# A change to a kernel

A Trainium2 kernel in raw Bass. Each change is traced through the code before it is run; then its result is given, and at the end why.

## The inputs

From the reference program:

~~~python
D_MODEL = 1024
BATCH = 1
SEQ = 256
DEPTH = 1
MIX_WIDTH = D_MODEL
MLSTM_WIDTH = MIX_WIDTH // 2
MLSTM_HEADS = 4
MLSTM_HEAD_DIM = MLSTM_WIDTH // MLSTM_HEADS
MLSTM_CHUNK = 128
MLSTM_M_INIT = -1e30
HYENA_WIDTH = MIX_WIDTH - MLSTM_WIDTH
HYENA_GROUPS = 4
HYENA_GROUP_DIM = HYENA_WIDTH // HYENA_GROUPS
HYENA_ORDER = 2
HYENA_DIRS = 2
HYENA_BANDS = 16
HYENA_EMB_DIM = 1 + 2 * HYENA_BANDS
HYENA_FILTER_HIDDEN = 64
HYENA_WINDOW_SHIFT = 0.05
HYENA_SLOW_DECAY = -math.log(1e-2) / 1.5
HYENA_FAST_DECAY = -math.log(1e-2) / 0.3
SHORT_CONV = 3
N_GATE_COLS = 4 * MLSTM_HEADS
PROJ_COLS = 4 * MLSTM_WIDTH + N_GATE_COLS + (HYENA_ORDER + 1) * HYENA_WIDTH
N_EXPERTS = 16
EC_CAPACITY_FACTOR = 2
EXPERT_FF = 2 * D_MODEL
RMS_EPS = 1e-6
DEPTH_2 = 2
CTX_LEN = 256
GRID_W = 64
HEAD_DIM = 64
NA_HEADS = 6
NA_WIN_ROWS = 8
NA_WIN_COLS = 16
GLA_HEADS = 4
GLA_DK = 32
GLA_DV = 64
GLA_RANK = 16
GLA_GATE_NORM = 16.0
GLA_CHUNK = 64
GQA_Q_HEADS = 6
GQA_KV_HEADS = 2
Q_BLOCK = 128
def setup_inputs(seed=0):
    out = dict(first_inputs(seed))
    for name, value in second_inputs(seed + 1).items():
        if name != "x":
            out[name + "_2"] = value
    return out
def setup_inputs(seed=0):
    import zlib
    import numpy as np
    out = dict(_drawn_inputs(seed))
    spreads = {}
    factors = {'g_mix': 4.938,
     'conv_qk_b': 23.071,
     'mlstm_norm_g': 8.0,
     'hy_freq': 3.54,
     'hyena_norm_g': 5.263,
     'g_ffn': 3.836,
     'g_final': 3.102,
     'ctx_2': 4.089,
     'b_ada_2': 5.517,
     'na_rpb_2': 64.0,
     'gla_wa2_2': 6.03,
     'gla_ba_2': 57.158,
     'gla_norm_w_2': 8.0,
     'gqa_qnorm_w_2': 8.0,
     'gqa_knorm_w_2': 8.0}
    for name, (base, spread) in spreads.items():
        noise = np.random.default_rng([zlib.crc32(name.encode()), seed]).standard_normal(out[name].shape)
        drawn = base * np.exp(spread * noise) if base else spread * noise
        out[name] = jnp.asarray(drawn.astype(out[name].dtype))
    for name, factor in factors.items():
        out[name] = (out[name] * factor).astype(out[name].dtype)
    return out
~~~

## The kernel

This version passes the check below. Parts that the changes do not touch are left out, as marked.

~~~python
from contextlib import ExitStack
import concourse.bass as bass
from concourse import mybir
import numpy as np
ALU = mybir.AluOpType
ACT = mybir.ActivationFunctionType
AX = mybir.AxisListType
F32 = mybir.dt.float32
P = 128
D = 1024
KD = D // P
T = 256
TT = T // P
W = 512
# ... lines 15 to 23 left out
LANES = 8
# ... lines 25 to 123 left out
def build(nc, I, out):
    ctx = ExitStack()
    with ctx:
        def sb(name, shape):
            return ctx.enter_context(nc.sbuf_tensor(name, shape, F32))
        def sem(name):
            return ctx.enter_context(nc.semaphore(name))
# ... lines 131 to 134 left out
        ring = sb("ring", [P, RING])
        par = sb("par", [P, n_cols])
        tab = sb("tab", [P, n_tab])
        XC = sb("XC", [P, KD, 2 * T])
# ... lines 139 to 161 left out
        def KS(o, which, n, k=1):
# ... lines 163 to 180 left out
        T1 = at(23600, 8 * T)
# ... lines 182 to 203 left out
        cpad = at(28324, KD, 32)
# ... lines 205 to 221 left out
        T2 = at(23600, 8 * T)
# ... lines 223 to 272 left out
        w_sum = [[at(9216 + 1024 * i, 4, T) for i in range(3)], [tabs(800, 4, T), tabs(1824, 4, T), XC[:, 0:4, T:2 * T]]]
# ... lines 274 to 285 left out
        def open_bank(pe, name, banks=ALL_BANKS):
            assert name not in place, name
            n = turn_of[banks] = turn_of.get(banks, -1) + 1
            b = banks[n % len(banks)]
            use = uses[b]
            uses[b] += 1
            place[name] = (b, use)
            if use:
                pe.wait_ge(free[b], use)
            return ps[b]
        def close_bank(ins, name):
            ins.then_inc(full[place[name][0]], 1)
        def read_bank(eng, name):
            b, use = place[name]
            eng.wait_ge(full[b], use + 1)
            return ps[b]
# ... lines 302 to 306 left out
            def step(ins, sem=None, frees=None):
                if frees is not None:
                    b, use = place[frees]
                    sem, value = free[b], use + 1
                else:
                    sem = sem or own
                    value = count(sem)
                ins.then_inc(sem, 1)
                eng.wait_ge(sem, value)
            def tell(sem):
                count(sem)
                eng.sem_inc(sem, 1)
# ... lines 319 to 326 left out
        landed = [sem(f"landed{i}") for i in range(LANES)]
# ... lines 328 to 358 left out
        (u_ready, lr_ready, zb_ready, abs_ready, log_ready, sums_ready, gsq_ready, gsqrt_ready,
         groot_ready, nm_ready, pe_ready, pn_ready, pt_ready, res_ready,
         mu_ready, cen_ready, csq_ready, lroot_ready, xhat_ready, sga_ready, hj_ready) = (
# ... lines 362 to 368 stand in the diff
        raw_cols, raw_ready = sem("raw_columns_ready"), sem("raw_operand_ready")
        raw_gate = sem("raw_gate_ready")
        late_used = sem("modulation_rows_added")
# ... lines 372 to 377 left out
        w_ada, w_in, w_out = I["w_ada"][0], I["w_in"][0], I["w_out"][0]
        def ada_slot(w, j):
            return w.rearrange("(k p) n -> p k n", p=P)[:, 2 * (j % 4):2 * (j % 4) + 2, 2048 * (j // 4):2048 * (j // 4) + 2048]
        column = {"q": 0, "k": 512, "v": 1024, "o": 1536, "x1": 2064, "x2": 2576, "z": 3088}
        ada_tiles = [(f"ada{j}", ada_slot(w_ada, j)) for j in range(12)]
        ada_tiles += [(f"ada{l}_{j}", ada_slot(I["w_ada_2"][l], j)) for l in range(2) for j in range((12, 4)[l])]
        stream, at_tile = ada_tiles[:4], 10
        for n, count in (("z", 0), ("x1", 0), ("q", 0), ("x2", 1), ("v", 1), ("o", 3), ("k", 4)):
            stream += [(n, cols(w_in, column[n], 512))] + ada_tiles[at_tile:at_tile + count]
            at_tile += count
        stream += [(f"out{j}", cols(w_out, 512 * j, 512)) for j in range(2)] + ada_tiles[at_tile:]
# ... lines 389 to 398 left out
        def row_before(i):
            return max([j for j in range(i) if row_buffer[j] == row_buffer[i]], default=None)
        n_before = len(stream)
        GROUPS = NE // 4
# ... lines 403 to 417 stand in the diff
            if st == C:
                part = slots[l]
            return lambda *names: [(f"{n}{'xc'[st]}{l}", part[n]) for n in names]
        slots, start = [{}, {}], 0
        for l, name, _, _, w, _, kt in context_blocks():
            slots[l][name] = I["context_weights"][start:start + P * kt * w].rearrange("(p k n) -> p k n", p=P, k=kt)
            start += P * kt * w
        c0, c1 = second(0, C), second(1, C)
        def two_parts(part, stage, name):
            return [(f"{stage}_a", part(name + "a")), (stage, part(name + "b"))]
        def four_parts(part, first, second, name):
            return [(stage, part(name + h)) for stage, h in zip((f"{first}_a", first, f"{second}_a", second), "abcd")]
# ... lines 430 to 439 left out
        CTX_STAGES += [(f"fr{j}", c0(f"fr{j}")) for j in range(11)] + [("mean1", []), ("var1", []), ("gates1", c1("gl_lr"))]
# ... lines 441 to 458 left out
        for s, (kind, i) in enumerate(STEPS):
            if kind == "down":
                g = i // 8
                for a in range(2):
                    stream.append((f"down{g}_{2 * (i % 8) + a}", I["w_down_slots"][2 * g + a, i % 8]))
            else:
                e = i // 2
                w = I["w_" + kind][0, e].rearrange("(h p s) n -> p h s n", p=P, s=2)
                stream += [(f"{kind}{e}_{h}", w[:, h]) for h in (2 * (i % 2), 2 * (i % 2) + 1)]
            if s in CTX_AT:
                stream += CTX_STAGES[CTX_AT[s]][1]
        n_moe = len(stream)
        for l in range(2):
            part = second(l, X)
# ... lines 473 to 481 stand in the diff
                if s in CTX_AT:
                    done.append(next(engine))
                    assert done[-1] == CTX_STAGES[CTX_AT[s]][0], (done[-1], CTX_STAGES[CTX_AT[s]])
            return run
        LEVELS = [256, 128, 64, 32, 16, 8, 4, 2, 1]
# ... lines 487 to 490 left out
        dead = {"ada0_9": 5120, "ada0_10": 0, "ada0_11": 16424}
# ... lines 492 to 498 stand in the diff
            landing.append(count[n % LANES])
            size = int(np.prod(src.shape[1:]))
# ... lines 501 to 518 stand in the diff
        def slot(n, src):
            b = int(np.prod(src.shape[2:]))
            if n in early:
                return at(early[n], int(np.prod(src.shape[1:])) // b, b)
            return ring[:, slice(*place_of[n])].rearrange("p (a b) -> p a b", b=b)
        freed = []
        ADA = [[("rows", "ada", j)] for j in range(4)] + [[("turn", "ada", 0)], [("sum", "ada", 1)], [("turn", "ada", 1)], [("sum", "ada", 2)]]
        ADA += [[("rows", "ada", 10)], [("rows", "ada", 11)]]
        ADA_GROUPS = [("ada", j) for j in range(3)] + [("ada0_", j) for j in range(3)] + [("ada1_", 0)]
        for g in range(3, 7):
            name, j = ADA_GROUPS[g]
            ADA += [[("rows", name, 4 * j), ("turn", *ADA_GROUPS[g - 1])]] + [[("rows", name, 4 * j + h)] for h in range(1, 4)]
        ADA += [[("turn", "ada1_", 0)]]
        LATE = {n: name for n, (name, _) in enumerate(stream) if name[:4] == "late"}
        late_sum, late_row = at(24064, 2048), at(26112, W)
# ... lines 534 to 536 left out
        def ada_steps(rows, turn, summed):
            at_step = [0]
            def take_steps(count=1):
                for _ in range(count):
                    for kind, name, j in ADA[at_step[0]]:
                        if kind == "rows":
                            rows(name, j)
                        elif kind == "turn":
                            turn(name, j)
# ... lines 546 to 549 left out
        def pe_second(pe, take, release, release_with, skip):
# ... lines 551 to 557 left out
            def project(item, spec, banks, parts=1, st=None, turn=None, kt=KD, between={}):
                held = {}
                for h in range(parts):
                    w = take(item if parts == 1 else item[:-2] + "abcd"[h] + item[-2:])
                    for name, regions in spec:
                        if h == 0:
                            held[name] = open_bank(pe, name, banks)
                        for r, (rows_, region) in enumerate(regions):
                            last = all(r2[1] <= rows_[0] or rows_[1] <= r2[0] for r2, _ in regions[r + 1:])
                            for kk in range(kt // parts):
                                k = h * (kt // parts) + kk
                                if turn is not None and name == spec[0][0] and r == 0:
                                    pe.wait_ge(u_ready[st], KD * turn + k + 1)
# ... lines 571 to 583 left out
            def rank_and_gate(l, N, banks, turn):
                w = take("gl_g" + N)
                b = open_bank(pe, "gl_lr" + N, banks)
                for k in range(KD):
                    pe.wait_ge(u_ready[X], KD * turn + k + 1)
# ... lines 589 to 684 left out
            def level(n, st, run, N, banks):
                m_ = LEVELS[n]
# ... lines 687 to 755 left out
            def context():
# ... lines 757 to 791 left out
                def turn(n):
# ... lines 793 to 876 left out
            def raw_tile(name, w, c, turn, ks=range(KD)):
                b = ps[place[name][0]] if ks[0] else open_bank(pe, name)
                for k in ks:
                    if turn == 0 and k < 4:
                        pe.wait_ge(y_evac, 2 * GROUPS + k + 1)
                    else:
                        pe.wait_ge(raw_ready, KD * turn + k - 3)
# ... lines 884 to 904 left out
            def late_rows(i):
                pe.wait_ge(late_used, SUMMED + 4 * i)
                b = open_bank(pe, f"late_row{i}")
                for g in range(4):
                    m = mm(b[32 * g:32 * g + 32, :], ones[:, 0:32], late_sum[:, W * g:W * g + W], start=True, stop=True)
                close_bank(m, f"late_row{i}")
            def late_turn(i):
                bank, use = place[f"late_row{i}"]
                pe.wait_ge(free[bank], use + 1)
                b = open_bank(pe, f"late_col{i}")
                for x in range(4):
                    m = mm(b[:, 4 * x:4 * x + 4], late_row[:, P * x:P * x + P], ident[:, 0:P:32], start=True, stop=True)
                close_bank(m, f"late_col{i}")
            def latent(l):
# ... lines 919 to 926 stand in the diff
                        level(n, X, 1 + l, N, GLA_BANKS)
# ... lines 928 to 943 left out
                def out_begun(m_):
                    if m_ == 0:
                        pe.wait_ge(o_ready, 2 * l + 2)
                        held["w"] = take("wo0" + N)
                    b = open_bank(pe, f"wo{m_}_{N}", SCORE_BANKS)
                    for k in range(5):
                        mm(b[:, 0:T], held["w"][:, k, P * m_:P * m_ + P], oT[X][:, k, :], start=(k == 0), stop=False)
# ... lines 951 to 971 left out
                def turn(n):
# ... lines 973 to 1051 left out
                def product(o, tokens_, weights, turn=None):
                    for k in range(4):
                        if turn is not None:
                            pe.wait_ge(u_ready[X], KD * (2 * l + 1) + turn + k + 1)
                        m = mm(o, tokens_[:, k, :], weights[:, k, :], start=(k == 0), stop=(k == 3))
                    return m
                def hidden_turned(j):
                    pe.wait_ge(blocks_made, 2 * order(l, j) + 2)
# ... lines 1060 to 1064 left out
                (U11, U12), (U21, U22) = [[U[:, 4 * k:4 * k + 4, P * t:P * t + P] for k in range(2)] for t in range(2)]
                S1, S2, S3, S4 = tok_sum
                for j in range(1, 11):
                    only = j == 1
                    take(f"fi{j}{N}")
                    (B11, T3), (B21, B22) = weight_blocks(l, j)
# ... lines 1071 to 1104 stand in the diff
                    b = open_bank(pe, f"fo{m_}_{N}")
                    if m_ == 0:
# ... lines 1107 to 1112 left out
                            m = mm(b[:, 0:T], w[:, k, 0:P], HID[:, k, :], start=False, stop=(k == 21))
                        close_bank(m, f"fo{m_}_{N}")
# ... lines 1115 to 1122 stand in the diff
                    raw_queries(1, mean)
                else:
# ... lines 1125 to 1130 left out
        def _(pe):
            mm = nc.tensor.matmul
            taken = [0]
            def take(name):
                n = taken[0]
                assert stream[n][0] == name, (stream[n][0], name)
                taken[0] += 1
                pe.wait_ge(landed[n % LANES], landing[n])
                return slot(n, stream[n][1])
            def skip(name):
                assert stream[taken[0]][0] == name
                taken[0] += 1
                freed.append((late_used, SUMMED + 1 + sum(s is late_used for s, _ in freed)))
            def release(ins):
                ins.then_inc(drained, 1)
                freed.append((drained, 1 + sum(s is drained for s, _ in freed)))
            def release_with(name):
                b, use = place[name]
                freed.append((full[b], use + 1))
# ... lines 1150 to 1185 left out
            def ada_sum(name, g):
                pe.wait_ge(late_used, (0, 8, SUMMED)[g])
# ... lines 1188 to 1721 left out
        def dve_mixers(dve, step, tell):
            v = nc.vector
            tt, ts, stt = v.tensor_tensor, v.tensor_scalar, v.scalar_tensor_tensor
# ... lines 1725 to 1743 left out
            for i in range(2):
# ... lines 1745 to 1747 left out
                bb, fr = hhp[0:64, 1 + i:2 + i], hhp[0:64, 0:1]
# ... lines 1749 to 1972 left out
        def dve_moe(dve, step, tell, ada, context):
            v = nc.vector
            tt, ts, stt = v.tensor_tensor, v.tensor_scalar, v.scalar_tensor_tensor
# ... lines 1976 to 2058 left out
        def act_second(act, step, tell):
            a = nc.scalar.activation
            def evac(name, dst, f=ACT.Copy, o=0, n=2 * T, width=P, frees=True, **kw):
                b = read_bank(act, name)
                src = b[0:width, o:o + n]
                if len(dst.shape) == 3:
                    src = src.rearrange("p (a b) -> p a b", a=dst.shape[1])
                step(a(dst, src, f, **kw), frees=name if frees else None)
# ... lines 2067 to 2165 left out
            def raw_operand(turn, m):
                act.wait_ge(res_ready[X], KD * turn + m + 1)
                if m == 0:
                    act.wait_ge(raw_cols, turn + 1)
# ... lines 2170 to 2179 left out
            def context():
# ... lines 2181 to 2291 left out
                keys_turned(1, N)
                yield "na_v1"
# ... lines 2294 to 2299 stand in the diff
                evac("gl_qk" + N, glqk[:, 0, :], n=T, frees=False, scale=32 ** -0.5)
                evac("gl_qk" + N, glqk[:, 1, :], o=T, n=T)
# ... lines 2302 to 2305 left out
                evac("gl_v" + N, glv)
                for n in range(2, 6):
                    level(n, X, 1 + l)
                evac("ga_q0" + N, gaq[:, 0:2, :])
                upper(X, N)
                evac("ga_q1" + N, gaq[:, 2, :], n=T)
# ... lines 2312 to 2350 left out
                def turned_hidden(j):
                    evac(f"fh{j}_{N}", HID[:, 2 * j:2 * j + 2, :])
                    tell(hj_ready[X])
                for j in range(1, 11):
                    b = read_bank(act, f"f1{j}_{N}")
                    step(a(first_copy, b[:, 0:T], ACT.Copy), p1_copied)
                    if j == 1:
                        for i in range(2):
                            act.wait_ge(raw_gate, 2 * l + i + 1)
                            step(a(rawt[:, i, :], rawt[:, i, :], ACT.Silu, bias=cc[:, i:i + 1]))
# ... lines 2361 to 2372 stand in the diff
                    remodulate(X, l, 1)
# ... lines 2374 to 2377 left out
            def first_modulation():
                root_table()
                for m in range(KD):
                    act.wait_ge(res_ready[X], m + 1)
                    step(a(T1[:, T * m:T * m + T], xT[:, m, :], ACT.Square), csq_ready[X])
# ... lines 2383 to 2394 left out
        def dve_second(dve, step, tell):
            v = nc.vector
            tt, ts, stt = v.tensor_tensor, v.tensor_scalar, v.scalar_tensor_tensor
# ... lines 2398 to 2491 left out
            def ahead_of(st, l, r):
# ... lines 2493 to 2497 left out
                step(ts(AB_[st], bias, ALPHA, None, ALU.mult))
            def raw_columns(l, r):
                ahead_of(X, l, r)
                step(tt(GA, A2[X], pc(f"ln{r + 1}_g_{l}", 0, 8), ALU.mult))
                step(ts(raw[:, :, T], GA, -1.0, None, ALU.mult))
                step(v.tensor_copy(raw[:, :, T + 1], B2[X]), raw_cols)
            def raw_value(name, i, scale, shift=None):
# ... lines 2505 to 2508 left out
                else:
                    step(stt(out=t, in0=shift, scalar=b[:, T:T + 1], in1=b[:, 0:T], op0=ALU.mult, op1=ALU.add))
                    step(tt(t, t, scale, ALU.mult))
                return b, t
            def raw_queries(l, scale, shift=None):
                for i in range(3):
                    b, t = raw_value(f"rq{i}x{l}", i, scale, shift)
                    step(ts(naq[:, i, :], t, b[:, T + 1:T + 2], 0.125, ALU.add, ALU.mult), frees=f"rq{i}x{l}")
# ... lines 2517 to 2520 left out
                    tell(raw_gate)
# ... lines 2522 to 2531 stand in the diff
                    if i == 0:
                        dve.wait_ge(sga_ready[X], 11 * l + 1)
                    step(stt(out=HID[:, i, :], in0=t, scalar=b[:, T + 1:T + 2], in1=rawt[:, i, :], op0=ALU.add, op1=ALU.mult),
                         frees=f"rb{i}{N}")
            def centre(st, l, r):
                dve.wait_ge(mu_ready[st], 2 * l + r + 1)
                for m in range(KD):
                    x = ctx_x[st][:, m, :]
                    step(tt(x, x, mu, ALU.subtract), cen_ready[st])
                if st == C:
                    ahead_of(st, l, r)
            def normed(st, l, r):
# ... lines 2544 to 2546 left out
                for m in range(KD):
# ... lines 2548 to 2551 left out
                    step(stt(out=x, in0=x, scalar=pc(f"ln{r + 1}_g_{l}", m), in1=rs2, op0=ALU.mult, op1=ALU.mult), xhat_ready[st])
            def carried(st, l, r):
                n = 2 * l + r
                for m in range(KD):
# ... lines 2556 to 2575 stand in the diff
                        pc("b_ada_1", 16 * i, 16).rearrange("p (g i) -> p g i", i=4), ALU.add), frees=f"late_col{i}")
            def context():
                N = "c0"
                step(ts(A2[C], mod2[:, 0, 8:16, C], 1.0, None, ALU.add))
# ... lines 2580 to 2665 left out
                for j in range(11):
                    if j == 10:
                        for m in range(KD):
                            residual(C, 0, f"fr{m // 2}_{N}", m, T * (m % 2), 40, m % 2 == 1)
                    yield f"fr{j}"
# ... lines 2671 to 2690 left out
            def latent(l):
                N = f"x{l}"
                if l == 0:
# ... lines 2694 to 2699 stand in the diff
                step(tt(qe, qe, bc(glqk[:, 0, :], 1, 2, T), ALU.mult), qe_ready)
                for n in range(3, 8):
# ... lines 2702 to 2719 left out
                for j in range(NU // 4 + 1):
# ... lines 2721 to 2744 left out
                    if j == 4:
                        step(stt(out=og[X], in0=og[X], scalar=pc(f"gla_norm_{l}"), in1=grt, op0=ALU.mult, op1=ALU.mult))
# ... lines 2747 to 2754 left out
                weight_sums(l, 1)
                normed(X, l, 0)
                (U11, U12), (U21, U22) = [[U[:, 4 * k:4 * k + 4, P * t:P * t + P] for k in range(2)] for t in range(2)]
                S1, S2, S3, S4 = tok_sum
                dve.wait_ge(u_ready[X], KD * (2 * l + 1) + 4)
                step(tt(S3, U11, U21, ALU.subtract), sums_made)
                dve.wait_ge(u_ready[X], KD * (2 * l + 1) + 8)
                step(tt(S1, U21, U22, ALU.add), sums_made)
                step(tt(S2, S1, U11, ALU.subtract), sums_made)
                step(tt(S4, U12, S2, ALU.subtract), sums_made)
                raw_gates(N)
                for j in range(1, 11):
                    n = order(l, j)
                    dve.wait_ge(p1_copied, n + 1)
                    b2, b1 = read_bank(dve, f"f2{j}_{N}"), read_bank(dve, f"f1{j}_{N}")
# ... lines 2770 to 2775 stand in the diff
                    step(tt(blocks[:, 1:4:2, :], bc(with_seventh, 1, 2, T), b3[:].rearrange("p (i t) -> p i t", i=2), ALU.add), blocks_made)
                    step(tt(with_sixth, with_sixth, b3[:, T:2 * T], ALU.add), frees=f"f3{j}_{N}")
                    b4 = read_bank(dve, f"f4{j}_{N}")
                    step(tt(blocks[:, 2, :], with_sixth, b4[:, 0:T], ALU.add), frees=f"f4{j}_{N}")
                    dve.wait_ge(sga_ready[X], 11 * l + j + 1)
                    if j > 1:
# ... lines 2782 to 2800 stand in the diff
                    raw_queries(1, rs2, mu)
                    carried(X, l, 1)
# ... lines 2803 to 2817 left out
        def pool_second(pool, step, tell):
            def levels(st, run, N):
                for n in range(8):
# ... lines 2821 to 2824 left out
                        else:
                            pool.wait_ge(lev_used, 7 * run + n - 1 - (n - 2 > 2))
# ... lines 2827 to 2839 stand in the diff
                pool.wait_ge(s_ww, 32 * (l + 1))
                step(nc.gpsimd.tensor_tensor(WW[:, 1:42, :], WW[:, 1:42, :], bc(tb2("neg_col"), 1, 41, 64), ALU.add), ww_ready)
                for n in range(NU):
                    pool.wait_ge(sums_inverted, NU * l + n + 1)
                    step(nc.gpsimd.tensor_scalar(Pr[n % 8], Pr[n % 8], sm[:, n % 8:n % 8 + 1], None, ALU.mult), pn_ready[X])
                for r in range(2):
# ... lines 2846 to 2853 stand in the diff
            context, first_modulation, latent = act_second(act, step, tell)
            act_moe(act, step, tell, act_mixers(act, step, tell), context)
# ... lines 2856 to 2871 left out
        def _(sp):
            for dst, src in ((hw1[0:33, :], I["hy_w1"][0]), (hfe[0:33, :], I["features"]), (hhp[0:64, 0:3], I["hy_cols"])):
                sp.dma_start(dst, src).then_inc(s_hid, 16)
            for dst, src in ((hw2[0:64, :], I["hy_w2"][0]), (w3[0:64, :], I["hy_w3"][0]), (par[:], I["params"])):
                sp.dma_start(dst, src).then_inc(s_fil, 16)
            def load(n):
# ... lines 2878 to 2883 stand in the diff
            sp.dma_start(xT, I["xT"].rearrange("(k p) t -> p k t", p=P)).then_inc(s_x, 16)
            load(0)
            sp.dma_start(tab[:], I["tables1"]).then_inc(s_load, 16)
            for n in range(1, 4):
                load(n)
            sp.dma_start(bv, I["b_v"].to_broadcast([P, W])).then_inc(s_row, 16)
            sp.dma_start(bg, I["b_gates"].to_broadcast([P, NG])).then_inc(s_row, 16)
            sp.dma_start(wg, I["w_gates"].rearrange("p (k n) -> p k n", k=KD)).then_inc(s_row, 16)
            sp.dma_start(wr, I["w_router"].rearrange("p (k n) -> p k n", k=KD)).then_inc(s_row, 16)
            def load_row(i):
                if i < 2:
                    read_bank(sp, ("filt111", "kim11")[i])
                if row_before(i) is not None:
                    sp.wait_ge(late_used, row_before(i) + 1)
                sp.dma_start(row_place(i), modulation_row(i)).then_inc(row_landed(i)[0], 16)
            rows_behind = {"x1": range(6), "q": range(6, 10), "x2": range(10, 12)}
            for n in range(4, n_before):
                if stream[n][0] == "ada0_9":
                    sp.wait_ge(y_ready, 2)
                if stream[n][0] == "ada0_10":
                    read_bank(sp, "num111")
                if stream[n][0] == "ada0_11":
                    sp.wait_ge(p_ready, 1)
                load(n)
                for i in rows_behind.get(stream[n][0], ()):
                    load_row(i)
            sp.wait_ge(yh_ready, 2)
            sp.dma_start(XC[:, :, T:2 * T], I["ctxT"].rearrange("(k p) t -> p k t", p=P)).then_inc(s_x, 16)
            for n in range(n_before, len(stream)):
                if n == n_before:
                    sp.wait_ge(h_ready, 2)
                    sp.wait_ge(*freed[in_queries])
                if n == n_before + 6:
                    sp.wait_ge(ht_ready, 4)
                if n == n_before + 12:
                    sp.wait_ge(xs_ready, 8)
                    sp.wait_ge(ct_ready, 2)
# ... lines 2921 to 2927 stand in the diff
                    else:
                        sp.wait_ge(o_ready, 3)
                        bank, use = place["late_col2"]
                        sp.wait_ge(free[bank], use + 1)
                    for half in range(2):
                        src_ = bass.AP(I["rpb"].tensor, (l * 42) * P, [[1, 64], [P, 42 - half], [1, 64]])
                        sp.dma_start(WW[64 * half:64 * half + 64, half:42, :], src_).then_inc(s_ww, 16)
                load(n)
            for j in range(4):
                sp.wait_ge(out_ready, 2 * j + 2)
# ... lines 2938 to 2944 stand in the diff
        x = np.tile(np.asarray(x).reshape(-1), reps)
        return x.reshape(-1, P).T
    i = inputs
    b_in = np.asarray(i["b_in"])[0]
    by_tile = lambda w: np.ascontiguousarray(np.pad(w, ((0, 0), (0, 16))).reshape(KD, P, -1).transpose(1, 0, 2).reshape(P, -1))
    a["w_router"] = by_tile(np.asarray(i["w_router"])[0])
    a["w_gates"] = by_tile(np.asarray(i["w_in"])[0][:, 4 * W:4 * W + NG])
# ... lines 2952 to 2954 left out
    c2 = np.stack([c(i["c_2"]), c(i["c_ctx_2"])], -1).reshape(P, 16)
    parts.append(c2)
    two = {"gla_norm": ("gla_norm_w_2", 2), "qnorm": ("gqa_qnorm_w_2", 2), "knorm": ("gqa_knorm_w_2", 2), "gla_ba": ("gla_ba_2", 1)}
    for l in range(2):
        for n, _ in COLS2:
            src, reps = two.get(n, (n + "_2", 1))
            parts.append(c(np.asarray(i[src])[l], reps))
    a["params"] = np.ascontiguousarray(np.concatenate(parts, 1))
    a["tables1"], a["tables2"], a["tables3"] = tables()
    a["features"] = features()
    a["hy_cols"] = np.ascontiguousarray(np.stack([np.asarray(i[n])[0] for n in ("hy_freq", "hy_b1", "hy_b2")], 1))
    a["b_v"] = np.ascontiguousarray(b_in[None, 1024:1536])
    a["b_gates"] = np.ascontiguousarray(b_in[None, 2048:2064])
    rpb = np.asarray(i["na_rpb_2"])[:, :, 4:11, :].reshape(2, 42, 31)
    a["rpb"] = np.ascontiguousarray(np.pad(rpb, ((0, 0), (0, 0), (48, P - 79))))
    w = np.asarray(i["gla_wa2_2"])
    wa = np.stack([np.pad(w[:, d], ((0, 0), (16 * d, 16 - 16 * d), (0, 0))) for d in range(2)], 1)
    a["gla_wa2"] = np.ascontiguousarray(np.tile(wa.transpose(2, 0, 1, 3), (4, 1, 1, 1)))
    blocks = [np.asarray(i[key])[l].reshape(-1, P, np.asarray(i[key]).shape[2])[k:k + kt, :, c0:c0 + w].transpose(1, 0, 2).reshape(-1)
              for l, _, key, c0, w, k, kt in context_blocks()]
    a["context_weights"] = np.concatenate(blocks)
    w = np.asarray(i["w_down"])[0].reshape(NE // 2, 2, FF // 256, P, 2 * D)
# ... lines 2977 to 2982 stand in the diff
    a["ctxT"] = np.ascontiguousarray(np.asarray(i["ctx_2"])[0].T)
    return a
def kernel(**inputs):
# ... lines 2986 to 2994 left out
    return np.ascontiguousarray(r.results[0]["out"].T)[None]
~~~

## The check

Each version is built for the chip and then run in the instruction-level simulator with its race detector on. The run must end, and the outputs must be finite and agree with the reference within bounds. A version can fail by a data race, a semaphore race, a deadlock, NaN or inf, wrong values, a read of memory that it has not written, or a refusal by the build. The simulator fills memory that was never written with NaN and refuses most reads of bytes that still belong to an earlier tile.

## Change 1, to the kernel above

~~~diff
--- before.py
+++ after.py
@@ -362,7 +362,7 @@
             [sem(n + "_x"), sem(n + "_ctx")] for n in names.split())
         ww_ready, sums_inverted = sem("bias_masked"), sem("softmax_sums_inverted")
         six_ready = sem("six_tiles_summed")
-        sums_made, pool_sums = sem("weight_and_token_sums"), sem("weight_sums_by_pool")
+        sums_made = sem("weight_and_token_sums")
         p1_copied, blocks_made = sem("first_product_copied"), sem("gates_joined_and_hidden_by_token")
         gnorm_ready = sem("gqa_normed_x")
         ab_ready = sem("modulation_ready_ctx")
@@ -403,15 +403,13 @@
         UNITS = 8
         def second(l, st):
             wi, wo = I["w_in_2"][l], I["w_out_2"][l]
-            back = I["w_ffn_out_2"][l].rearrange("(k p) n -> p k n", p=P)
             part = {n: cols(wi, a, w) for n, a, w in
                     (("gl_g", 1664, 288), ("gl_lr", 1920, 32), ("gl_qkv", 1152, 512), ("gl_kv", 1280, 384), ("ga_q", 1952, 384),
                      ("ga_kv", 2336, 256), ("na_q", 0, 384), ("na_k", 384, 384), ("na_v", 768, 384))}
             part |= {"ga_k": cols(wi, 2336, P), "nv": I["w_values_2"][l].rearrange("(k p) n -> p k n", p=P)}
             part |= {f"wo{j}": cols(wo, 512 * j, 512) for j in range(2)}
             part |= {f"fi{j}": I["w_ffn_in_slots"][l, j] for j in range(11)}
-            part |= {f"fo{m}": back[:, :, P * m:P * m + P] for m in range(KD)}
-            part |= {f"fr{j}": back[:, 2 * j:2 * j + 2, :] for j in range(11)}
+            part |= {f"fo{m}": I["w_ffn_out_slots"][l, m] for m in range(KD)}
             part |= {n + "ab"[h]: src[:, 4 * h:4 * h + 4] for n, src in list(part.items()) if n[:2] not in ("fi", "fo", "fr") for h in range(2)}
             part |= {n + "abcd"[h]: cols(wi, a, w)[:, 2 * h:2 * h + 2] for n, a, w in
                      (("gl", 1152, 800), ("ga", 1952, 640), ("na_kv", 384, 768)) for h in range(4)}
@@ -473,9 +471,10 @@
             stream += part("na_q", "gl_g", "gl_qkv", "ga_q", "ga_k", "na_k", "nv", "wo0", "wo1")
             for j in range(11):
                 stream += part(f"fi{j}")
-                if l == 0 and 0 < j < 9:
-                    stream.append((f"late{j - 1}", ada_slot(I["w_ada_2"][1], j + 3)))
-            stream += part(*[f"fo{m}" for m in range(KD)])
+            for m in range(KD):
+                stream += part(f"fo{m}")
+                if l == 0:
+                    stream.append((f"late{m}", ada_slot(I["w_ada_2"][1], m + 4)))
         def stages_of(engine):
             done = []
             def run(s):
@@ -492,7 +491,8 @@
         early |= {n: dead[name] for n, (name, _) in enumerate(stream) if name in dead}
         in_queries = [name for name, _ in stream].index("ada0_11")
         landing, count = [], [0] * LANES
-        place_of, after = [], []
+        place_of, after, after_late = [], [], []
+        is_late = [name[:4] == "late" for name, _ in stream]
         top = 0
         for n, (name, src) in enumerate(stream):
             count[n % LANES] += 16
@@ -501,18 +501,21 @@
             if n in early:
                 place_of.append((early[n] + RING, early[n] + RING + size))
                 after.append(n - LANES)
+                after_late.append(-1)
                 continue
             if top + size > RING:
                 top = 0
             over = [m for m in range(n) if place_of[m][0] < top + size and top < place_of[m][1]]
             place_of.append((top, top + size))
-            after.append(max(over + [n - LANES]))
+            over.append(n - LANES)
+            after.append(max([m for m in over if m < 0 or not is_late[m]], default=-1))
+            after_late.append(max([m for m in over if m >= 0 and is_late[m]], default=-1))
             top += size
         fi_slot = {(l, j): n for l in range(2) for j in range(11) for n, (name, _) in enumerate(stream) if name == f"fi{j}x{l}"}
         def order(l, j):
             return 10 * l + j - 1
         def weights_summed(l, j):
-            return 24 * l + (2 if j == 1 else 2 * j + 4)
+            return 44 * l + (4 if j == 1 else 4 * j + 4)
         def weight_blocks(l, j):
             w = slot(fi_slot[l, j], stream[fi_slot[l, j]][1])
             return [[w[:, 4 * k:4 * k + 4, T * f:T * f + T] for f in range(2)] for k in range(2)]
@@ -919,8 +922,12 @@
                 N, bk = f"x{l}", MAIN_BANKS
                 if l == 0:
                     raw_queries(0)
+                if l:
+                    late_rows(2)
                 rank_and_gate(l, N, bk, 2 * l)
                 forget_gates(X, l, N, bk)
+                if l:
+                    late_turn(2)
                 whole(gla(X, l, N, bk))
                 def levels(*ns):
                     for n in ns:
@@ -1071,34 +1078,28 @@
                     T1, T2, T4 = w_sum[j % 2]
                     b = open_bank(pe, f"f1{j}_{N}")
                     product(b[:, 0:T], U11, B11, turn=0 if only else None)
-                    pe.wait_ge(sums_made, weights_summed(l, j) - 1)
+                    b2 = open_bank(pe, f"f2{j}_{N}")
+                    product(b2[:, 0:T], U12, B21, turn=4 if only else None)
+                    pe.wait_ge(sums_made, weights_summed(l, j) - 3)
                     if only:
-                        pe.wait_ge(sums_made, 24 * l + 3)
+                        pe.wait_ge(sums_made, 44 * l + 5)
                     close_bank(product(b[:, T:2 * T], S3, T3), f"f1{j}_{N}")
-                    b = open_bank(pe, f"f2{j}_{N}")
-                    product(b[:, 0:T], U12, B21, turn=4 if only else None)
-                    pe.wait_ge(sums_made, weights_summed(l, j))
+                    pe.wait_ge(sums_made, weights_summed(l, j) - 2)
                     if only:
-                        pe.wait_ge(sums_made, 24 * l + 5)
-                    close_bank(product(b[:, T:2 * T], S2, T2), f"f2{j}_{N}")
+                        pe.wait_ge(sums_made, 44 * l + 7)
+                    close_bank(product(b2[:, T:2 * T], S2, T2), f"f2{j}_{N}")
                     if j > 1:
                         hidden_turned(j - 1)
-                    if l == 0 and j in (6, 10):
-                        late_rows(1 + j // 10)
                     b = open_bank(pe, f"f3{j}_{N}")
-                    pe.wait_ge(pool_sums, 2 * order(l, j) + 1)
+                    pe.wait_ge(sums_made, weights_summed(l, j) - 1)
                     product(b[:, T:2 * T], S1, T1)
-                    pe.wait_ge(pool_sums, 2 * order(l, j) + 2)
+                    pe.wait_ge(sums_made, weights_summed(l, j))
                     close_bank(product(b[:, 0:T], U22, T4), f"f3{j}_{N}")
                     b = open_bank(pe, f"f4{j}_{N}")
                     if only:
-                        pe.wait_ge(sums_made, 24 * l + 6)
+                        pe.wait_ge(sums_made, 44 * l + 8)
                     close_bank(product(b[:, 0:T], S4, B22), f"f4{j}_{N}")
                     release_with(f"f4{j}_{N}")
-                    if l == 0 and j < 9:
-                        skip(f"late{j - 1}")
-                    if l == 0 and j == 7:
-                        late_turn(1)
                 pe.wait_ge(hj_ready[X], 10 * l + 9)
                 for m_ in range(KD):
                     w = take(f"fo{m_}{N}")
@@ -1115,8 +1116,12 @@
                     else:
                         close_bank(tile(b[:, 0:T], w, 0, HID, kt=22), f"fo{m_}_{N}")
                     release_with(f"fo{m_}_{N}")
-                    if l == 0 and m_ == 0:
-                        late_turn(2)
+                    if l == 0:
+                        skip(f"late{m_}")
+                    if l == 0 and m_ == 3:
+                        late_rows(1)
+                    if l == 0 and m_ == 4:
+                        late_turn(1)
                     if m_:
                         mean(1, m_ - 1)
                 if l == 0:
@@ -2294,6 +2299,8 @@
                 yield "state1"
             def latent(l):
                 N = f"x{l}"
+                if l:
+                    evac("late_row2", late_row)
                 gates(X, l, N)
                 forget_gates(X, l, N)
                 gate_logs(X, l)
@@ -2361,12 +2368,12 @@
                         tell(sga_ready[X])
                     else:
                         turned_hidden(j - 1)
-                    if l == 0 and j in (6, 10):
-                        evac(f"late_row{1 + j // 10}", late_row)
                     act.wait_ge(blocks_made, 2 * order(l, j) + 1)
                     step(a(sga[:, j % 2, :].rearrange("p (i t) -> p i t", i=2), blocks[:, 0:2, :], ACT.Silu))
                     tell(sga_ready[X])
                 turned_hidden(10)
+                if l == 0:
+                    evac("late_row1", late_row)
                 centred_squares(X, l, 1, N)
                 norm_root(X, l, 1, N)
                 if l == 0:
@@ -2522,10 +2529,12 @@
             def weight_sums(l, j):
                 n = fi_slot[l, j]
                 (B11, B12), (B21, B22) = weight_blocks(l, j)
-                T2 = w_sum[j % 2][1]
+                T1, T2, T4 = w_sum[j % 2]
                 dve.wait_ge(landed[n % LANES], landing[n])
                 step(tt(B12, B22, B12, ALU.subtract), sums_made)
                 step(tt(T2, B12, B11, ALU.add), sums_made)
+                step(tt(T1, B22, T2, ALU.subtract), sums_made)
+                step(tt(T4, B21, T2, ALU.subtract), sums_made)
             def raw_hidden(l, N):
                 for i in range(2):
                     b, t = raw_value(f"rb{i}{N}", 2 + i, rs2, mu)
@@ -2556,20 +2565,19 @@
                     x = ctx_x[st][:, m, :]
                     dve.wait_ge(u_ready[st], KD * (n + 1) + m + 1)
                     step(ts(x, x, ALPHA, AB_[st][:, m:m + 1], ALU.mult, ALU.add))
-            def late_half(i, k):
+            def late_slot(i):
                 n = next(n for n, name in LATE.items() if name == f"late{i}")
                 w = slot(n, stream[n][1])
-                c = cpad[:, 2 * (i % 4) + k, 0:1]
-                if k == 0:
-                    if i == 4:
-                        read_bank(dve, "late_row1")
-                    dve.wait_ge(landed[n % LANES], landing[n])
-                if i % 4 == 0 and k == 0:
-                    step(ts(late_sum, w[:, k, :], c, None, ALU.mult))
-                else:
-                    step(stt(out=late_sum, in0=w[:, k, :], scalar=c, in1=late_sum, op0=ALU.mult, op1=ALU.add))
-                if k:
-                    tell(late_used)
+                if i == 4:
+                    read_bank(dve, "late_row1")
+                dve.wait_ge(landed[n % LANES], landing[n])
+                for k in range(2):
+                    c = cpad[:, 2 * (i % 4) + k, 0:1]
+                    if i % 4 == 0 and k == 0:
+                        step(ts(late_sum, w[:, k, :], c, None, ALU.mult))
+                    else:
+                        step(stt(out=late_sum, in0=w[:, k, :], scalar=c, in1=late_sum, op0=ALU.mult, op1=ALU.add))
+                tell(late_used)
             def late_columns(i):
                 b = read_bank(dve, f"late_col{i}")
                 step(tt(mod2[:, 1, 16 * i:16 * i + 16, X].rearrange("p (g i) -> p g i", i=4), b[:, 0:16].rearrange("p (i g) -> p g i", g=4),
@@ -2694,6 +2702,8 @@
                     raw_queries(0, rs)
                     enlarge(X)
                 gate_sums(X, l)
+                if l:
+                    late_columns(2)
                 for n in range(3):
                     level(n, X, 1 + l)
                 dve.wait_ge(qe_exp, l + 1)
@@ -2770,6 +2780,8 @@
                     step(tt(with_sixth, first_copy, b2[:, T:2 * T], ALU.add))
                     step(tt(with_seventh, with_sixth, b1[:, T:2 * T], ALU.add), frees=f"f1{j}_{N}")
                     step(tt(blocks[:, 0, :], first_copy, b2[:, 0:T], ALU.add), frees=f"f2{j}_{N}")
+                    if j == 1:
+                        raw_hidden(l, N)
                     if j < 10:
                         weight_sums(l, j + 1)
                     b3 = read_bank(dve, f"f3{j}_{N}")
@@ -2782,19 +2794,15 @@
                         read_bank(dve, f"fh{j - 1}_{N}")
                     step(tt(hid_tok, sga[:, j % 2, :].rearrange("p (i t) -> p i t", i=2), blocks[:, 2:4, :], ALU.mult), blocks_made)
                     if j == 1:
-                        raw_hidden(l, N)
                         carried(X, l, 0)
-                    if l == 0 and 2 <= j < 10:
-                        late_half(j - 2, 0)
-                        late_half(j - 2, 1)
-                    if l == 0 and j == 7:
-                        late_columns(1)
-                if l == 0:
-                    late_columns(2)
                 if l == 0:
                     raw_columns(l, 1)
                 for m in range(KD):
+                    if l == 0:
+                        late_slot(m)
                     residual(X, l, f"fo{m}_{N}", m, 0, 40, True)
+                    if l == 0 and m == 5:
+                        late_columns(1)
                 centre(X, l, 1)
                 normed(X, l, 1)
                 if l == 0:
@@ -2827,13 +2835,6 @@
                     for x in range(2):
                         step(nc.gpsimd.tensor_tensor(hat[st][n % 2][:, x, :], ex[st][n % 2][:, x, :], glqk[:, x, :], ALU.mult),
                              lev_ready if x else None)
-            def weight_sums(l):
-                for j in range(1, 11):
-                    _, (B21, B22) = weight_blocks(l, j)
-                    T1, T2, T4 = w_sum[j % 2]
-                    pool.wait_ge(sums_made, weights_summed(l, j))
-                    step(nc.gpsimd.tensor_tensor(T1, B22, T2, ALU.subtract), pool_sums)
-                    step(nc.gpsimd.tensor_tensor(T4, B21, T2, ALU.subtract), pool_sums)
             levels(C, 0, "c0")
             for l in range(2):
                 levels(X, 1 + l, f"x{l}")
@@ -2846,8 +2847,6 @@
                     for k in range(1, 6):
                         pool.wait_ge(res_ready[X], KD * (2 * l + r + 1) + k + 1)
                         step(nc.gpsimd.tensor_tensor(six, six if k > 1 else xT[:, 0, :], xT[:, k, :], ALU.add), six_ready if k == 5 else None)
-                    if r == 0:
-                        weight_sums(l)
         @block.scalar
         def _(act):
             step, tell = chain(act, act_own)
@@ -2878,6 +2877,8 @@
                 name, src = stream[n]
                 if after[n] >= 0:
                     sp.wait_ge(*freed[after[n]])
+                if after_late[n] >= 0:
+                    sp.wait_ge(*freed[after_late[n]])
                 v = slot(n, src)
                 sp.dma_start(v, src).then_inc(landed[n % LANES], 16)
             sp.dma_start(dlt, I["hy_deltas"].to_broadcast([P, 4 * W])).then_inc(s_dlt, 16)
@@ -2921,7 +2922,7 @@
                     sp.dma_start(arena[:, 0:n_tab2], I["tables2"]).then_inc(s_tab2, 16)
                     sp.dma_start(wa2, I["gla_wa2"]).then_inc(s_tab2, 16)
                     sp.dma_start(tab[:, 2 * P:2 * P + n_tab3], I["tables3"]).then_inc(s_tab2, 16)
-                if stream[n][0] in ("ga_kx0", "na_qx1"):
+                if stream[n][0] in ("ga_kx0", "nvx1"):
                     l = int(stream[n][0][-1])
                     if l == 0:
                         sp.wait_ge(x3_ready, KD)
@@ -2938,7 +2939,7 @@
                 sp.dma_start(out.rearrange("(k p) t -> p k t", p=P)[:, 2 * j:2 * j + 2], xT[:, 2 * j:2 * j + 2]).then_inc(s_out, 16)
             sp.wait_ge(s_out, 64)
 _DIRECT = ["w_ada", "w_in", "w_out", "hy_w1", "hy_w2", "hy_w3", "hy_deltas", "w_gate", "w_up",
-           "w_ada_2", "w_in_2", "w_out_2", "w_ffn_out_2"]
+           "w_ada_2", "w_in_2", "w_out_2"]
 def kernel_arrays(inputs):
     a = {n: np.ascontiguousarray(inputs[n]) for n in _DIRECT}
     def c(x, reps=1):
@@ -2977,6 +2978,8 @@
     a["w_down_slots"] = np.ascontiguousarray(w.transpose(0, 2, 3, 1, 4))
     w = np.asarray(i["w_ffn_in_2"]).reshape(2, KD, P, 2, 11, 256)
     a["w_ffn_in_slots"] = np.ascontiguousarray(w.transpose(0, 4, 2, 1, 3, 5)).reshape(2, 11, P, KD, 512)
+    w = np.asarray(i["w_ffn_out_2"]).reshape(2, 22, P, KD, P)
+    a["w_ffn_out_slots"] = np.ascontiguousarray(w.transpose(0, 3, 2, 1, 4))
     w = np.asarray(i["w_in_2"])
     a["w_values_2"] = np.ascontiguousarray(np.concatenate([w[:, :, 768:1152], w[:, :, 2464:2592]], 2))
     a["xT"] = np.ascontiguousarray(np.asarray(i["x"])[0].T)
~~~

### Trace

1. The hunks in order:
   - `pool_sums` goes.
   - `back` and `fr{j}` leave `second`, and `fo{m}` comes from `w_ffn_out_slots`.
   - `late{m}` moves from behind `fi` to behind `fo{m}`.
   - `after` splits into `after` and `after_late`.
   - `weights_summed` becomes 44 per layer.
   - PE `latent` gains `late_rows(2)`/`late_turn(2)` at l=1.
   - The PE j loop opens f1 and f2 together, and all its sums waits move to `sums_made`.
   - `skip`, `late_rows(1)` and `late_turn(1)` move into the fo loop.
   - ACT moves its two `late_row` evacuations.
   - DVE computes T1 and T4, `raw_hidden` moves up, and `late_slot` and `late_columns` move.
   - Pool `weight_sums` goes.
   - SP gains a wait, and the layer-1 WW load moves from `na_qx1` to `nvx1`.
   - The host arrays change.

2. Shapes. `reshape(2, 22, P, KD, P)` with `transpose(0, 3, 2, 1, 4)` gives [2, 8, 128, 22, 128]. Thus `[l, m]` is [P, 22, P], equal to the old `back[:, :, P*m:P*m+P]`, and size 2816 is unchanged. Who still needs `fr{j}`? Only `c0(f"fr{j}")`, and for st == C `part = slots[l]`, filled from `context_weights`. On the host that array reads `i[key]`, the raw inputs, so dropping the name from `_DIRECT` does not starve it.

3. `sums_made` counts.
   - Layer 0: `weight_sums(l, 1)` makes B12=1, T2=2, T1=3, T4=4. Then S3=5, S1=6, S2=7, S4=8.
   - j=2 makes 9..12, and `4*j+4` = 12. j=10 makes 41..44, and 44 matches. Layer 1 starts at 44.
   - PE waits at j=1: T3 needs 1 and S3 needs 5; T2 needs 2 and S2 needs 7; T1 needs 3, with S1 (6) covered by the 7; T4 needs 4; S4 needs 8.
   - At j=6, `weights_summed` = 28, and the waits run 25, 26, 27, 28 in the order of the four steps. All match.

4. Is `w_sum[(j+1)%2]` overwritten while PE still reads it for j-1? DVE reads full f1{j} and f2{j} before `weight_sums(l, j+1)`. The Trainium skill (TensorE) states that matmuls start and complete in program order, so f3{j-1} and f4{j-1} have finished. The ring slot: `release_with(f4{j})` follows the wait on T4, so DVE's reads of B21 and B22 precede the refill. T1 and T4 have SBUF inputs starting at partition 0, legal for VectorE.

5. f1 and f2 are open at once. They are two banks, each with one group at a time: `b[:, 0:T]` ends before `b[:, T:2*T]` starts. A start in f1's bank clears only f1's bits, and that first group is already summed.

6. `raw_hidden` moved before f3 of j=1. It waits `sga_ready >= 11*l+1`. ACT tells that after f1's copy and the two Silu steps, which need `raw_gate`, told by `raw_gates(N)` before the loop. ACT waits `blocks_made` only afterwards, so no cycle forms. It now runs between `with_seventh` and its use. Whether `raw_value`'s scratch `t` shares bytes with those temporaries is in left-out lines.

7. Order of `freed`. The stream has fo{m}, late{m}. PE does take fo, release_with, `skip(late{m_})`, so indices agree and the assert holds. DVE's `late_slot` tells `late_used` once each, SUMMED+1..SUMMED+8, matching `skip`'s counts.

8. The split waits. PE progress and DVE progress are now separate, so a newest late entry no longer hides an older fo entry, nor the reverse. A late `n-LANES` goes to `after_late`, so the landed lane stays ordered. Negative entries give -1 or less, which `load` skips.

9. First trip of the fo loop: DVE `late_slot(0)` waits only for its landing, then residual 0 waits for fo0. At m=3 PE issues `late_rows(1)`, which needs SUMMED+4. DVE's `late_slot(3)` comes before residual 3 and after residual 2, and fo2 is closed by then. No cycle. DVE's `late_slot(4)` waits full of late_row1, so `late_sum` is not rewritten under the matmuls. At m=4 `late_turn(1)` waits ACT's evacuation, which stands right after `turned_hidden(10)`. `late_columns(1)` after residual 5 reads a bank PE filled at m=4. Last trip: `late_slot(7)` makes SUMMED+8.

10. PSUM rotation. `late_row1` and `late_col1` add two default openings inside the fo loop, where `mean(1, ...)` is called. From m=2 the openings up to fo7 are fo2, fo3, late_row1, fo4, late_col1, fo5, fo6, fo7, eight in all. Could fo7 come back to mean's bank? That would need `mean` to open its bank ahead of these and to draw from an eight-bank default set; the lines of `mean` and the bank sets are left out. It remains an open risk, not a finding.

11. `late_sum` must now live until layer 1. Its columns are 24064..26112, while T1 and T2 cover 23600..25648. Does `centred_squares(X, 0, 1)` write there? Its target is left out. The earlier version's SP wait on late_col2 before the WW load suggests WW shares bytes with these late buffers. That load was not ordered after the squares and was clean. If WW does cover `late_sum`, the squares lie elsewhere. This is inference, not proof.

12. Layer 1. PE `late_rows(2)` waits SUMMED+8, and ACT's evacuation of `late_row2` is its first act of `latent(1)`. It writes `late_row` only after full, which follows `late_turn(1)` on PE, so the earlier read is over. `late_turn(2)` then fills late_col2, and DVE frees it after `gate_sums`. SP waits for that free before WW, at `nvx1`. Before late_turn PE needs only `na_qx1` and `gl_gx1`, both earlier in the stream, so SP's block cannot starve it. Left at `na_qx1` it would have hung; the moved name closes that.

13. One reader of mod2 columns 32:48 for layer 1, the feed-forward gate at offset 40, reads late in layer 1, after `late_columns(2)` in DVE order. Columns 16:32 arrive within layer 0.

14. Forecast. No printed line breaks a count or forms a cycle. The riskiest new access is `late_sum` kept across the layer boundary, closed towards WW by SP's wait on late_col2; the bank rotation of step 10 ranks next, a possible deadlock resting on unseen lines. A pass is the likelier result.

Verdict before the run: it passes the check (chance of passing: 70 in 100).

### Result

The version passed the check. It also gave the right result on a Trainium2 chip.

## Why change 1 passed

A near version failed with a data race:

~~~text
RaceCondition: Single-core race (core 0)
WRITE(ring) without proper synchronization with prior op READ(ring) which is PE instruction #5965, but this WRITE is only synchronized with PE instructions through #5962. The current op is SDMA packets on HWDGE queue of SP (qSPDynamicHW) engines 0,1,2,3,4,5,6,7,8,9,10,11,12,13,14,15 (#352 on engine 0).
Prior Instruction I-7276 :  PE Matmult out=[dt.float32@ps6_set:[[512, 128], [1, 256]]] in=[dt.float32@arena_set+18944:[[29100, 128], [1, 256]], dt.float32@ring_set+7168:[[16384, 128], [1, 128]]] start_tensor_calc=False stop_tensor_calc=False tile_size=(128, 128) tile_position=(0, 0) 
[cut]
~~~

From that version to this one:

~~~diff
--- before.py
+++ after.py
@@ -492,5 +492,6 @@
         in_queries = [name for name, _ in stream].index("ada0_11")
         landing, count = [], [0] * LANES
-        place_of, after = [], []
+        place_of, after, after_late = [], [], []
+        is_late = [name[:4] == "late" for name, _ in stream]
         top = 0
         for n, (name, src) in enumerate(stream):
@@ -501,4 +502,5 @@
                 place_of.append((early[n] + RING, early[n] + RING + size))
                 after.append(n - LANES)
+                after_late.append(-1)
                 continue
             if top + size > RING:
@@ -506,5 +508,7 @@
             over = [m for m in range(n) if place_of[m][0] < top + size and top < place_of[m][1]]
             place_of.append((top, top + size))
-            after.append(max(over + [n - LANES]))
+            over.append(n - LANES)
+            after.append(max([m for m in over if m < 0 or not is_late[m]], default=-1))
+            after_late.append(max([m for m in over if m >= 0 and is_late[m]], default=-1))
             top += size
         fi_slot = {(l, j): n for l in range(2) for j in range(11) for n, (name, _) in enumerate(stream) if name == f"fi{j}x{l}"}
@@ -2874,4 +2878,6 @@
                 if after[n] >= 0:
                     sp.wait_ge(*freed[after[n]])
+                if after_late[n] >= 0:
+                    sp.wait_ge(*freed[after_late[n]])
                 v = slot(n, src)
                 sp.dma_start(v, src).then_inc(landed[n % LANES], 16)
~~~

The easiest place to break is the refill of the ring once `fo{m}` and `late{m}` alternate in the stream. PE reads `fo` slots and DVE reads `late` slots, so their entries in `freed` come from different engines. DVE runs `late_slot(m)` before `residual(X, l, f"fo{m}_{N}", ...)`. The `late_used` tick for `late{m}` therefore shows that products up to `fo{m-1}` were consumed, and says nothing of `fo{m}`.

The near version kept only `max(over + [n - LANES])`. Where that maximum is a `late` entry, SP waits for DVE alone and may overwrite an `fo` slot that PE is still reading. Its message fits: a ring WRITE from SP's queue, synchronized with PE only through #5962, against matmul #5965 reading `ring_set+7168`, 128 columns wide, with 256 columns from `arena_set+18944`. That is likely a product of an `fo` slot with `HID`; the message does not name the refilling stream entry.

This version takes one maximum over non-late entries and one over late entries, and `load` waits for both: `sp.wait_ge(*freed[after_late[n]])` stands beside the old wait. The rule comes from the code: one maximum over stream order suffices only while a later release implies the earlier ones, which releases from two engines do not give by themselves.

The trace in hindsight. The forecast was right. Step 8 decided it: "a newest late entry no longer hides an older fo entry" is the near version's fault, though no slot was worked through with numbers. Step 14 ranked `late_sum` as riskiest and left out the ring refill, where the near version broke. Steps 6, 10 and 11 rested on left-out lines (the scratch of `raw_value`, the banks of `mean`, the target of `centred_squares`), and step 11 on inference; step 12 takes `forget_gates` to need no later tile. The pass shows none of these broke the simulated run, and the chip run gave the right result. Hanging at `na_qx1` was not run.

To carry over. When slots released by two engines alternate in one ring, check that a refill waits for the newest overlapping slot of each engine, since one engine's later release need not imply the other's earlier one.
